# A change to a kernel

A Trainium2 kernel in raw Bass. Each change is traced through the code before it is run; then its result is given, and at the end why.

## The inputs

From the reference program:

~~~python
D_MODEL = 1024
BATCH = 1
SEQ = 128
DEPTH = 1
DEC_BATCH = 1
DEC_SEQ = 1024
PAST_LEN = 256
GRID_W = 64
W_A = 256
W_B = 256
W_C = 512
HEAD_C = 64
H_C = W_C // HEAD_C
D_MIX = W_A + W_B + W_C
CONV_A = 3
CONV_B = 31
LORA_W = 64
LORA_A = 64
N_DIR = 2
OFF_B = 4 * W_A
OFF_C = OFF_B + 3 * W_B
SHIFT_W = 3 * W_C + N_DIR * LORA_W + N_DIR * LORA_A
OFF_G = OFF_C + SHIFT_W
D_IN = OFF_G + W_C
RMS_EPS = 1e-6
LN_EPS = 1e-5
GN_EPS = 64e-5
kernel_name = "hybrid_conv_rwkv7_flow_step"
_drawn_inputs = setup_inputs
def setup_inputs(seed: int = 0) -> dict:
    key = jax.random.key(seed)
    ks = jax.random.split(key, 32)
    nrm = lambda i, shape, s: jax.random.normal(ks[i], shape, jnp.float32) * s
    L = DEPTH
    return {
        'x_prompt': nrm(0, (BATCH, SEQ, D_MODEL), 1.0),
        'x_sample': nrm(1, (DEC_BATCH, DEC_SEQ, D_MODEL), 1.0),
        'c': nrm(2, (DEC_BATCH, D_MODEL), 1.0),
        'state_rwkv': nrm(3, (DEC_BATCH, DEPTH, N_DIR, H_C, HEAD_C, HEAD_C), 0.3),
        'c_ctx': nrm(4, (D_MODEL,), 1.0),
        'ada_w': nrm(5, (L, D_MODEL, 3 * D_MODEL), 0.5 * D_MODEL ** -0.5),
        'ada_b': nrm(6, (L, 3 * D_MODEL), 0.02),
        'g_pre': 1.0 + nrm(7, (L, D_MODEL), 0.05),
        'g_post': 1.0 + nrm(8, (L, D_MODEL), 0.05),
        'w_in': nrm(9, (L, D_MODEL, D_IN), D_MODEL ** -0.5),
        'conv_a': nrm(10, (L, CONV_A, W_A), CONV_A ** -0.5),
        'conv_b': nrm(11, (L, CONV_B, W_B), CONV_B ** -0.5),
        'conv_b_bias': nrm(12, (L, W_B), 0.02),
        'ln_b_g': 1.0 + nrm(13, (L, W_B), 0.05),
        'ln_b_b': nrm(14, (L, W_B), 0.02),
        'mu': jax.random.uniform(ks[15], (L, SHIFT_W), jnp.float32, 0.1, 0.9),
        'w0': jax.random.uniform(ks[16], (L, N_DIR, W_C), jnp.float32, -4.0, 1.0),
        'w2': nrm(17, (L, N_DIR, LORA_W, W_C), 0.1 * LORA_W ** -0.5),
        'a0': nrm(18, (L, N_DIR, W_C), 0.5),
        'a2': nrm(19, (L, N_DIR, LORA_A, W_C), 0.1 * LORA_A ** -0.5),
        'k_k': 0.85 + nrm(20, (L, W_C), 0.05),
        'k_a': 1.0 + nrm(21, (L, W_C), 0.05),
        'r_k': nrm(22, (L, H_C, HEAD_C), 0.1),
        'gn_g': 1.0 + nrm(23, (L, W_C), 0.05),
        'gn_b': nrm(24, (L, W_C), 0.02),
        'w_out': nrm(25, (L, D_MIX, D_MODEL), D_MIX ** -0.5),
    }
def setup_inputs(seed=0):
    import zlib
    import numpy as np
    out = dict(_drawn_inputs(seed))
    spreads = {}
    factors = {'state_rwkv': 7.734,
     'g_post': 3.986,
     'conv_b_bias': 8.0,
     'ln_b_g': 8.0,
     'ln_b_b': 49.869,
     'w2': 4.072,
     'gn_g': 5.306,
     'gn_b': 24.182}
    for name, (base, spread) in spreads.items():
        noise = np.random.default_rng([zlib.crc32(name.encode()), seed]).standard_normal(out[name].shape)
        drawn = base * np.exp(spread * noise) if base else spread * noise
        out[name] = __import__('jax').numpy.asarray(drawn.astype(out[name].dtype))
    for name, factor in factors.items():
        out[name] = (out[name] * factor).astype(out[name].dtype)
    return out
~~~

## The kernel

This version passes the check below. Parts that the changes do not touch are left out, as marked.

~~~python
from contextlib import ExitStack
import concourse.bass as bass
from concourse import mybir
ALU = mybir.AluOpType
ACT = mybir.ActivationFunctionType
F32 = mybir.dt.float32
P = 128
D_MODEL = 1024
KT = D_MODEL // P
SEQ, DEC_SEQ = 128, 1024
GRID_W = 64
ROWS = DEC_SEQ // GRID_W
TP, TS = 2, 132
W = TS + DEC_SEQ + 2
NB = 3
NC = W // NB
D_MIX = 1024
CONV_A, CONV_B = 3, 31
HEAD = 64
# ... lines 20 to 22 left out
UNROLL = 4
# ... lines 24 to 27 left out
for _name, _rows in (("c_ctx", 8), ("c", 8), ("g_pre", 8), ("conv_b_bias", 2), ("ln_b_g", 2), ("ln_b_b", 2),
                     ("mu", 14), ("w0", 8), ("a0", 8), ("k_k", 4), ("k_a", 4), ("r_k", 4), ("gn_g", 4),
                     ("gn_b", 4), ("conv_a", 6)):
# ... lines 31 to 34 left out
PIECES = [("u2", 5), ("u1", 4), ("gb", 6), ("xa", 0), ("cg", 2), ("bg", 1), ("ga", 3),
          ("mix", 7), ("mix", 8), ("mix", 9), ("mix", 10), ("mix", 11), ("mix", 12), ("mix", 13),
          ("gc", 14), ("gc", 15)]
TILES = [kind for kind, _ in PIECES for _ in range(2)]
MIX0 = TILES.index("mix")
MIXES = TILES.count("mix")
GC0 = TILES.index("gc")
# ... lines 42 to 47 stand in the diff
                       conv_a, conv_b, conv_b_bias, ln_b_g, ln_b_b, mu, w0, w2, a0, a2, k_k, k_a,
                       r_k, gn_g, gn_b, w_out, y_prompt, y_sample, new_state):
    ctx = ExitStack()
    with ctx:
        def sb(name, *shape):
            return ctx.enter_context(nc.sbuf_tensor(name, [P, *shape], F32))
# ... lines 54 to 59 stand in the diff
        q = hT[:, 4:8, :]
        zc = sb("zc", 18, W)
        rT, kT, vT, kkT = (zc[:, 4 * n:4 * n + 4, :] for n in range(4))
        lwT, laT = zc[:, 16, :], zc[:, 17, :]
        zflat = zc[:, :, :].rearrange("p a w -> p (a w)")
        xtok = zflat[:, 0:9 * D_MODEL].rearrange("p (i d) -> p i d", i=9)
# ... lines 66 to 70 left out
        smod = sb("smod", 16)
# ... lines 72 to 76 left out
        epst = sb("epst", 4)
        lvl = sb("lvl", LEVELS, P)
        eye = sb("eye", P)
        heads = sb("heads", P)
# ... lines 81 to 84 left out
        def carve(start=0):
            at = [start]
            def take(*shape):
                n = 1
                for s in shape:
                    n *= s
                v = arena[:, at[0]:at[0] + n]
                at[0] += n
                assert at[0] <= ARENA, at[0]
                if len(shape) == 1:
                    return v
                names = "abcd"[:len(shape)]
                return v.rearrange(f"p ({' '.join(names)}) -> p {' '.join(names)}",
                                   **{names[i]: shape[i] for i in range(len(shape))})
# ... lines 99 to 101 left out
        def col(name, i):
            return cols(name)[:, i:i + 1]
# ... lines 104 to 150 left out
        take = carve()
        ring = take(RING, PIECE)
        T = take(10, W)
        va, vb = T[:, 0, 0:P], T[:, 0, P:2 * P]
# ... lines 155 to 160 stand in the diff
        part1 = ExitStack()
        def sem1(name):
            s = part1.enter_context(nc.semaphore(name))
            sems1.append(s.num)
            return s
        sems1 = []
        s_vec = sem1("vectors_landed")
        s_w2 = sem1("lora_landed")
        s_x = [sem1(f"x_landed_{i}") for i in range(3)]
# ... lines 170 to 175 stand in the diff
        s_act = sem1("act_chain")
        s_vt = sem1("vectors_transposed")
        s_vc = sem1("vectors_copied")
        s_tm = sem1("tanh_of_modulation")
# ... lines 180 to 190 left out
        s_z = sem1("tile_projected")
# ... lines 192 to 230 left out
        with nc.Block() as block:
            @block.sync
            def _(sp):
                def flat(a):
                    names = "abcd"[:len(a.shape)]
                    return a if len(names) == 1 else a.rearrange(f"{' '.join(names)} -> ({' '.join(names)})")
                given = {"c_ctx": c_ctx, "c": c, "g_pre": g_pre, "conv_b_bias": conv_b_bias, "ln_b_g": ln_b_g,
                         "ln_b_b": ln_b_b, "mu": mu, "w0": w0, "a0": a0, "k_k": k_k, "k_a": k_a, "r_k": r_k,
                         "gn_g": gn_g, "gn_b": gn_b, "conv_a": conv_a}
                for name, (r0, n) in VEC_ROWS.items():
                    sp.dma_start(va[r0:r0 + n, :], flat(given[name]).rearrange("(r p) -> r p", p=P)).then_inc(s_vec, 16)
                sp.dma_start(vb[0:N_CB, :], conv_b.rearrange("a j (h p) -> (a j h) p", p=P)).then_inc(s_vec, 16)
# ... lines 243 to 271 stand in the diff
            @block.gpsimd
            def _(pool):
                n_pool = [0]
                def link(ins):
                    n_pool[0] += 1
                    ins.then_inc(s_pool, 1)
                    pool.wait_ge(s_pool, n_pool[0])
                link(pool.memset(blocks, 1.0))
                for l in range(7):
                    b = 1 << l
                    m = blocks[:, l, :].rearrange("p (n b) -> p n b", b=b)
                    link(pool.affine_select(out=m, in_=m, compare_op=ALU.is_ge, fill=0.0, base=0,
                                            pattern=[[-b, P // b], [0, b]], channel_multiplier=1))
                    link(pool.affine_select(out=m, in_=m, compare_op=ALU.is_ge, fill=0.0, base=b - 1,
                                            pattern=[[b, P // b], [0, b]], channel_multiplier=-1))
# ... lines 287 to 292 left out
                for n, (sign, base) in enumerate(((1, -1), (1, 0), (-1, -1), (-1, 0))):
                    link(pool.affine_select(out=triw[:, n, :], in_=triw[:, n, :], compare_op=ALU.is_ge, fill=0.0,
                                            base=base, pattern=[[sign, P]], channel_multiplier=-sign))
# ... lines 296 to 306 left out
                for m in range(MIXES):
# ... lines 308 to 311 left out
                    pool.tensor_tensor(T[:, 2 + m % 2, 1:W - 1], raw[:, 0:W - 2], raw[:, 2:W], ALU.add).then_inc(s_sum, 1)
            @block.scalar
            def _(act):
# ... lines 315 to 321 left out
                act.activation(small[:, 18:34], vec[:, 0:16], ACT.Tanh, scale=0.5).then_inc(s_tm, 1)
                for i in range(9):
                    if i in (0, 1, 5):
                        act.wait_ge(s_x[(0, 1, 5).index(i)], 16)
                    if i:
                        act.wait_ge(s_ss, i)
                    act.activation(junk, xtok[:, i, :], ACT.Square, accum_out=ss[:, i:i + 1]).then_inc(s_ss, 1)
                act.wait_ge(s_ms, 1)
                act.activation(ss, ss, ACT.Sqrt).then_inc(s_sd, 1)
                act.wait_ge(s_sc, 1)
                for n in range(0, len(HT_BANKS), 2):
                    k, at, w, _, s = HT_BANKS[n]
                    act.wait_ge(s_xt, n + 1)
                    act.activation(hT[:, k, at:at + w], ps[:, n % 4, 0:w], ACT.Identity,
                                   bias=shf[:, k, s:s + 1], scale=scl[:, k, s:s + 1]).then_inc(s_ha, 1)
                def kk_norm(m):
                    act.wait_ge(s_kk, m + 1)
                    act.activation(T[:, 0, :], kkT[:, m, :], ACT.Square).then_inc(s_kq, 1)
                    for n in range(NB):
                        act.wait_ge(s_ks, NB * m + n + 1)
                        if n == 0 and m:
                            act.wait_ge(s_kn, m)
# ... lines 344 to 349 stand in the diff
                        act.activation(T[:, 2:4, cut], T[:, 0:2, cut], ACT.Square).then_inc(s_lq, 1)
                        act.wait_ge(s_lv, n + 1)
                        act.activation(T[:, 8, cut], ps[:, 7, 0:NC], ACT.Sqrt, bias=epst[:, 1:2]).then_inc(s_ls, 1)
                    for g in range(2):
                        act.wait_ge(s_lr, g + 1)
                        act.activation(T[:, 2 + g, :], T[:, g, :], ACT.Tanh, scale=0.5).then_inc(s_lt, 1)
                for j, kind in enumerate(TILES):
                    h, z = j % 2, zbanks(j)
                    if kind in ("u2", "gb", "ga", "gc", "xa", "mix"):
                        act.wait_ge(s_z, j + 1)
                    if kind == "u2":
                        act.activation(as3(T[:, h, :]), z, ACT.Tanh, scale=0.5).then_inc(s_th, 1)
                    elif kind == "gb":
                        act.activation(as3(T[:, 6 + h, :]), z, ACT.Tanh, scale=0.5).then_inc(s_th, 1)
                    elif kind == "xa":
                        act.activation(as3(vT[:, h, :]), z, ACT.Copy).then_inc(s_xa, 1)
                    elif kind == "ga":
                        act.activation(as3(vT[:, 2 + h, :]), z, ACT.Tanh, scale=0.5).then_inc(s_th, 1)
                    elif kind == "mix":
# ... lines 369 to 372 left out
                        act.activation(as3(T[:, 8 + m % 2, :]), z, ACT.Copy).then_inc(s_raw, 1)
                    elif kind == "gc":
# ... lines 375 to 377 left out
                        act.activation(as3(T[:, 4 + i, :]), z, ACT.Tanh, scale=0.5).then_inc(s_th, 1)
# ... lines 379 to 386 left out
            def _(pe):
# ... lines 388 to 392 left out
                mods = smod[:, :].rearrange("p (s k) -> p k s", k=KT)
# ... lines 394 to 410 left out
                def layer_norm():
                    pe.wait_ge(s_cv, 2)
                    for n in range(NB):
                        cut = slice(n * NC, (n + 1) * NC)
# ... lines 415 to 417 left out
                        pe.matmul(ps[:, 6, 0:NC], ones[:, :], T[:, 5, cut], start=False, stop=True).then_inc(s_lm, 1)
# ... lines 419 to 422 left out
                        pe.matmul(ps[:, 7, 0:NC], ones[:, :], T[:, 3, cut], start=False, stop=True).then_inc(s_lv, 1)
                def kk_norm(m):
                    pe.wait_ge(s_kq, m + 1)
                    for n in range(NB):
                        if n == 2:
                            pe.wait_ge(s_kd, NB * m + 1)
                        elif m:
                            pe.wait_ge(s_kd, NB * m)
                        pe.matmul(ps[:, 6 + n % 2, 0:NC], heads[:, :], T[:, 0, n * NC:(n + 1) * NC],
                                  start=True, stop=True).then_inc(s_ks, 1)
                pe.wait_ge(s_const, 2)
                pe.wait_ge(s_w2, 32)
# ... lines 435 to 441 stand in the diff
                    if j >= 2:
                        pe.wait_ge(*read_by(j - 2))
                    for b in range(NB):
                        for k in range(KT):
# ... lines 446 to 451 stand in the diff
                        kk_norm(j - MIX0 - 5)
            @block.vector
            def _(dve):
                n_dve = [0]
                def link(ins):
                    n_dve[0] += 1
                    ins.then_inc(s_dve, 1)
                    dve.wait_ge(s_dve, n_dve[0])
# ... lines 460 to 466 left out
                dve.tensor_scalar(omu[:, :], cols("mu"), -1.0, 1.0, ALU.mult, ALU.add)
                dve.wait_ge(s_tm, 1)
                link(dve.scalar_tensor_tensor(out=smod[:, :], in0=small[:, 18:34], scalar=1.0, in1=vec[:, 0:16],
                                              op0=ALU.add, op1=ALU.mult))
                dve.tensor_scalar(smod[:, :], smod[:, :], 0.5, None, ALU.mult).then_inc(s_smod, 1)
                dve.wait_ge(s_ss, 9)
                dve.tensor_scalar(ss, ss, 1.0 / D_MODEL, RMS_EPS, ALU.mult, ALU.add).then_inc(s_ms, 1)
                dve.wait_ge(s_sd, 1)
                link(dve.reciprocal(rs, ss))
# ... lines 476 to 482 stand in the diff
                dve.tensor_copy(shf[:, :, :], cols4[:, 0:KT, :])
                dve.scalar_tensor_tensor(out=scl[:, :, :], in0=cols4[:, KT:, :], scalar=1.0,
                                         in1=cols("g_pre").unsqueeze(2).to_broadcast([P, KT, 2]),
                                         op0=ALU.add, op1=ALU.mult).then_inc(s_sc, 1)
                dve.wait_ge(s_sc, 1)
                for n in range(1, len(HT_BANKS), 2):
                    k, at, w, _, s = HT_BANKS[n]
                    dve.wait_ge(s_xt, n + 1)
                    dve.tensor_scalar(hT[:, k, at:at + w], ps[:, n % 4, 0:w], scl[:, k, s:s + 1], shf[:, k, s:s + 1],
                                      ALU.mult, ALU.add).then_inc(s_hd, 1)
                def conv_taps(g, first, last):
                    x, o = T[:, 2 + g, :], T[:, 4 + g, :]
# ... lines 495 to 523 left out
                def layer_norm():
                    for n in range(NB):
                        cut = slice(n * NC, (n + 1) * NC)
                        dve.wait_ge(s_lm, n + 1)
                        dve.tensor_tensor(T[:, 0:2, cut], T[:, 4:6, cut],
                                          ps[:, 6, 0:NC].unsqueeze(1).to_broadcast([P, 2, NC]), ALU.subtract).then_inc(s_lx, 1)
# ... lines 530 to 533 left out
                    for g in range(2):
                        dve.tensor_scalar(T[:, g, :], T[:, g, :], col("ln_b_g", g), col("ln_b_b", g),
                                          ALU.mult, ALU.add).then_inc(s_lr, 1)
                    for g in range(2):
                        dve.wait_ge(s_lt, g + 1)
                        link(dve.scalar_tensor_tensor(out=T[:, 2 + g, :], in0=T[:, 2 + g, :], scalar=1.0, in1=T[:, g, :],
                                                      op0=ALU.add, op1=ALU.mult))
                        dve.scalar_tensor_tensor(out=T[:, 6 + g, :], in0=T[:, 2 + g, :], scalar=0.25, in1=T[:, 6 + g, :],
                                                 op0=ALU.mult, op1=ALU.mult).then_inc(s_yb, 1)
                def kk_norm(m):
                    dve.wait_ge(s_kd, NB * (m + 1))
                    link(dve.reciprocal(T[:, 1, :], T[:, 1, :]))
                    dve.tensor_tensor(kkT[:, m, :], kkT[:, m, :], T[:, 1, :], ALU.mult).then_inc(s_kn, 1)
# ... lines 547 to 552 stand in the diff
                        dve.wait_ge(s_th, h + 1)
                        dve.scalar_tensor_tensor(out=as3(T[:, 2 + h, :]), in0=as3(T[:, h, :]), scalar=1.0, in1=z,
                                                 op0=ALU.add, op1=ALU.mult).then_inc(s_glu, 1)
                        dve.wait_ge(s_glu, h + 1)
                        conv_taps(h, 0, 12)
                    elif kind == "gb":
                        dve.wait_ge(s_th, 3 + h)
                        dve.scalar_tensor_tensor(out=as3(T[:, 6 + h, :]), in0=as3(T[:, 6 + h, :]), scalar=1.0, in1=z,
                                                 op0=ALU.add, op1=ALU.mult).then_inc(s_gb, 1)
                        conv_taps(0, 12 + 10 * h, 22 + 9 * h)
                    elif kind == "cg":
                        dve.wait_ge(s_xa, h + 1)
                        dve.tensor_tensor(as3(vT[:, h, :]), as3(vT[:, h, :]), z, ALU.mult).then_inc(s_cx, 1)
# ... lines 566 to 572 left out
                    elif kind == "ga":
# ... lines 574 to 577 left out
                        dve.tensor_tensor(kkT[:, h, :], kkT[:, h, :], vT[:, 2 + h, :], ALU.mult).then_inc(s_ya, 1)
# ... lines 579 to 600 left out
        take = carve()
# ... lines 602 to 632 left out
        with nc.Block() as block:
            @block.vector
            def _(dve):
                dve.memset(hT[:, :, :], 0.0)
                for d in DIRS:
                    dve.memset(Ub[d], 0.0)
                    dve.memset(SU[d], 0.0)
                dve.memset(ls, 0.0)
                dve.memset(keep, 1.0).then_inc(s_set, 1)
                dve.wait_ge(s_set, 1)
                dve.memset(keep.rearrange("p (n c) -> p n c", c=C)[:, :, 0:1], 0.0)
# ... lines 644 to 648 left out
        def steps(solve, prepare, start=0):
# ... lines 650 to 653 left out
            with nc.Block() as block:
                @block.scalar
                def _(act):
# ... lines 657 to 749 left out
                def _(pe):
# ... lines 751 to 878 left out
                def _(pool):
                    n_pool = [0]
                    def link(ins):
                        n_pool[0] += 1
                        ins.then_inc(l_pool, 1)
                        pool.wait_ge(l_pool, n_pool[0])
                    def mask_level(d, l):
                        return pool.tensor_tensor(Um[d], Ub[d], lvl[:, l, :].unsqueeze(1).to_broadcast([P, PAIRS, P]), ALU.mult)
                    for t in range(N):
                        so, pr = solve[t], prepare[t]
                        def next_level(d, l):
                            pool.wait_ge(l_P[d], 5 * t + l - 1)
                            mask_level(d, l).then_inc(l_um[d], 1)
                        def b_keys(d):
                            if so:
                                pool.wait_ge(l_kt[d], 2 * t + 2)
                            pool.wait_ge(l_a, t + 1)
                            pool.tensor_tensor(GL[d][:, :, 0, :], chunk(kkT, pr[d]), av[:, :, d], ALU.mult).then_inc(l_b, 1)
                        def bonus_keys(d):
                            pool.wait_ge(l_kd, 2 * t + d + 1)
                            link(pool.tensor_tensor(kd[:, d], kd[:, d], chunk(rT, pr[d]), ALU.mult))
                            pool.tensor_tensor(chunk(q, pr[d]), chunk(q, pr[d]), kd[:, d], ALU.add).then_inc(l_q, 1)
                            pool.wait_ge(l_q, 2 * t + d + 1)
                        if so:
                            for l in (2, 3):
                                for d in DIRS:
                                    next_level(d, l)
                        if pr:
                            b_keys(0)
                            b_keys(1)
                        if so:
                            for l in (4, 5):
                                for d in DIRS:
                                    next_level(d, l)
                        if pr:
                            bonus_keys(0)
                            bonus_keys(1)
                            for d in DIRS:
                                if so:
                                    pool.wait_ge(l_P[d], 5 * t + 5)
                                pool.wait_ge(l_u[d], 2 * t + 2)
                                mask_level(d, 0).then_inc(l_um0[d], 1)
                            for d in DIRS:
                                pool.wait_ge(l_Y0[d], t + 1)
                                mask_level(d, 1).then_inc(l_um0[d], 1)
                @block.vector
                def _(dve):
                    n_dve = [0]
                    def link(ins):
                        n_dve[0] += 1
                        ins.then_inc(l_dve, 1)
                        dve.wait_ge(l_dve, n_dve[0])
# ... lines 931 to 1070 left out
        PC, SC = SEQ // C, DEC_SEQ // C
# ... lines 1072 to 1076 left out
        with nc.Block() as block:
            @block.sync
            def _(sp):
                sp.wait_ge(s_sz, 1)
                for d in DIRS:
                    for g in range(2):
                        r = slice(64 * g, 64 * g + 64)
                        sp.dma_start(stin[d].rearrange("p (a k) -> p a k", a=PAIRS)[r, :, r], state_in[d, g]).then_inc(s_sl, 16)
                sp.wait_ge(s_sc2, 1)
                for d in DIRS:
                    for g in range(2):
                        r = slice(64 * g, 64 * g + 64)
                        sp.dma_start(state_out[d, g], sout[d][r, :, r]).then_inc(s_ns, 16)
                sp.wait_ge(s_ns, 64)
            @block.tensor
            def _(pe):
                for d in DIRS:
                    for a in range(PAIRS):
                        last = pe.transpose(pairs(d, P)[:, a, :], SU[d][:, 0, a].rearrange("p b c -> p (b c)"), eye[:, :])
                last.then_inc(s_so, 1)
                pe.wait_ge(s_sl, 64)
                for d in DIRS:
                    for a in range(PAIRS):
                        last = pe.transpose(pairs(2 + d, P)[:, a, :], stin[d][:, P * a:P * a + P], eye[:, :])
                last.then_inc(s_st, 1)
            @block.vector
            def _(dve):
                dve.memset(stin[0], 0.0)
                dve.memset(stin[1], 0.0).then_inc(s_sz, 1)
                dve.wait_ge(s_so, 1)
                dve.tensor_copy(sout[0], pairs(0, P))
                dve.tensor_copy(sout[1], pairs(1, P)).then_inc(s_sc2, 1)
                dve.wait_ge(s_st, 1)
                for d in DIRS:
                    dve.tensor_copy(SU[d][:, 0].rearrange("p a b c -> p a (b c)"), pairs(2 + d, P))
        with nc.Fori(0, SC // UNROLL - 1) as i:
            at = [first_columns(TS, SC, UNROLL * i + n) for n in range(UNROLL + 1)]
            steps(at[:-1], at[1:])
        last = [first_columns(TS, SC, n) for n in range(SC - UNROLL, SC)]
# ... lines 1116 to 1158 stand in the diff
        s_st2 = [sem(f"output_stored_{i}") for i in range(XO)]
        with nc.Block() as block:
            @block.sync
            def _(sp):
                def store(i):
# ... lines 1164 to 1180 stand in the diff
                    sp.dma_start(xr[:, i % XO, :], x_prompt[0] if i == 0 else x_sample[0, P * (i - 1):P * i, :]).then_inc(s_xr[i % XO], 16)
                    if i >= XO - 1:
                        store(i - XO + 1)
                for i in range(9 - XO + 1, 9):
# ... lines 1185 to 1306 stand in the diff
_OUTS = [(1, SEQ, D_MODEL), (1, DEC_SEQ, D_MODEL), (1, 1, 2, 8, 64, 64)]
def kernel(**inputs):
    import numpy as _np
    import concourse.bacc as _bacc
# ... lines 1311 to 1323 left out
~~~

## The check

Each version is built for the chip and then run in the instruction-level simulator with its race detector on. The run must end, and the outputs must be finite and agree with the reference within bounds. A version can fail by a data race, a semaphore race, a deadlock, NaN or inf, wrong values, a read of memory that it has not written, or a refusal by the build. The simulator fills memory that was never written with NaN and refuses most reads of bytes that still belong to an earlier tile. The race detector takes semaphore waits and drains, with what follows from them, as order. Queue order serves between TensorE's matmuls and transposes, except in the row-tile case below; on another engine it does not order a compute instruction's write after an earlier compute instruction's read, whatever the distance. It also counts as data races, when nothing orders them, two engines on one PSUM bank and 32-partition quadrant, reads included; two matmuls from different row tiles of one tiling mode into one bank and quadrant; and two Pool instructions in which different Q7 cores both read or both write the same 16 partitions, the cores being counted from each operand's start partition. A wait on an engine's compute instruction covers its earlier compute instructions. Most reads of SBUF or PSUM bytes last written under another tensor's name are refused, padding included.

## Change 1, to the kernel above

~~~diff
--- before.py
+++ after.py
@@ -42,6 +42,9 @@
 RING = 3
 PIECE = 2048
 N_ADA = KT
+GATE_AFTER = 5
+LOADS = [("ada", k) for k in range(KT)] + [("z", n) for n in range(GATE_AFTER)] + \
+        [("gate", k) for k in range(KT // 2)] + [("z", n) for n in range(GATE_AFTER, len(PIECES))]
 HT_BANKS = [(k, TP, P, 0, 0) for k in range(KT)] + \
            [(k, TS + 512 * g, 512, 1 + 4 * g, 1) for g in range(2) for k in range(KT)]
 def hybrid_step_kernel(nc, x_prompt, x_sample, c, state_rwkv, c_ctx, ada_w, ada_b, g_pre, g_post, w_in,
@@ -54,6 +57,7 @@
         def sem(name):
             return ctx.enter_context(nc.semaphore(name))
         ps = ctx.enter_context(nc.psum_tensor("ps", [P, 8, 512], F32))
+        gate_dram = nc.dram_tensor("gate_scratch", [2, D_MODEL], F32, kind="Internal").ap()
         mix_dram = nc.dram_tensor("mix_scratch", [8, P, W], F32, kind="Internal").ap()
         hT = sb("hT", KT, W)
         y = hT[:, 0:4, :]
@@ -155,6 +159,7 @@
         junk = T[:, 1, 0:D_MODEL]
         spare = T[:, 2:6, :].rearrange("p a w -> p (a w)")
         row, adab = spare[0:2, 0:2048], spare[0:2, 2048:4096]
+        grow, gpost = T[0:2, 8, 0:D_MODEL], T[0:2, 9, 0:D_MODEL]
         blocks = T[:, 6, 0:7 * P].rearrange("p (l j) -> p l j", l=7)
         triw = T[:, 7, 0:4 * P].rearrange("p (l j) -> p l j", l=4)
         ss, rs = small[:, 0:9], small[:, 9:18]
@@ -170,6 +175,9 @@
         s_adab = sem1("ada_b_landed")
         s_wl = [sem1(f"weights_landed_{i}") for i in range(RING)]
         s_wu = sem1("weights_used")
+        s_gu = sem1("gate_weights_used")
+        s_gr = sem1("gate_row_ready")
+        s_gst = sem1("gate_row_stored")
         s_const = sem1("constants_built")
         s_pool = sem1("pool_chain")
         s_dve = sem1("dve_chain")
@@ -243,29 +251,36 @@
                 def spill(first, tiles, ready, count, spilled):
                     sp.wait_ge(ready, count)
                     sp.dma_start(mix_dram[first:first + 2].rearrange("m p w -> p m w"), tiles).then_inc(spilled, 16)
-                for n in range(N_ADA + len(PIECES)):
+                for n, (kind, k) in enumerate(LOADS):
                     if n >= RING:
-                        last = n - RING
-                        if last < N_ADA:
-                            sp.wait_ge(s_wu, last + 1)
-                        else:
-                            sp.wait_ge(s_z, 2 * (last - N_ADA + 1))
+                        before, m = LOADS[n - RING]
+                        used, per = {"ada": (s_wu, 1), "gate": (s_gu, 1), "z": (s_z, 2)}[before]
+                        sp.wait_ge(used, per * (m + 1))
                     slot = ring[:, n % RING, :]
-                    if n < N_ADA:
-                        sp.dma_start(slot, ada_w[0, n * P:(n + 1) * P, 0:2048]).then_inc(s_wl[n % RING], 16)
+                    if kind == "ada":
+                        sp.dma_start(slot, ada_w[0, k * P:(k + 1) * P, 0:2048]).then_inc(s_wl[n % RING], 16)
+                    elif kind == "gate":
+                        sp.dma_start(slot.rearrange("p (k n) -> p k n", k=2),
+                                     ada_w[0, 2 * k * P:2 * (k + 1) * P, 2048:3072].rearrange("(k p) n -> p k n", p=P)).then_inc(s_wl[n % RING], 16)
                     else:
-                        at = 256 * PIECES[n - N_ADA][1]
+                        at = 256 * PIECES[k][1]
                         sp.dma_start(slot.rearrange("p (k n) -> p k n", k=KT),
                                      w_in[0, :, at:at + 256].rearrange("(k p) n -> p k n", p=P)).then_inc(s_wl[n % RING], 16)
                     if n == 0:
                         for s in range(2):
                             sp.dma_start(adab[s:s + 1, :], ada_b[:, 0:2048]).then_inc(s_adab, 16)
-                    if n == N_ADA + MIX0 // 2 + RING:
+                            sp.dma_start(grow[s:s + 1, :], ada_b[:, 2048:3072]).then_inc(s_adab, 16)
+                            sp.dma_start(gpost[s:s + 1, :], g_post).then_inc(s_adab, 16)
+                    if (kind, k) == ("z", GATE_AFTER + 1):
+                        sp.wait_ge(s_gr, 1)
+                        sp.dma_start(gate_dram, grow).then_inc(s_gst, 16)
+                    if (kind, k) == ("z", MIX0 // 2 + RING):
                         spill(0, kkT[:, 0:2, :], s_ya, 2, s_sa)
-                    if n == N_ADA + MIX0 // 2 + RING + 1:
+                    if (kind, k) == ("z", MIX0 // 2 + RING + 1):
                         spill(2, T[:, 6:8, :], s_yb, 2, s_sb)
                 spill(4, T[:, 4:6, :], s_gc, 2, s_sg)
                 spill(6, T[:, 6:8, :], s_gc, 4, s_sg)
+                sp.wait_ge(s_gst, 16)
                 sp.wait_ge(s_sg, 32)
                 sp.wait_ge(s_sa, 16)
                 sp.wait_ge(s_sb, 16)
@@ -344,6 +359,7 @@
                         act.activation(T[:, 1, n * NC:(n + 1) * NC], ps[:, 6 + n % 2, 0:NC], ACT.Sqrt,
                                        bias=epst[:, 2:3]).then_inc(s_kd, 1)
                 def layer_norm():
+                    act.wait_ge(s_gst, 16)
                     for n in range(NB):
                         cut = slice(n * NC, (n + 1) * NC)
                         act.wait_ge(s_lx, n + 1)
@@ -435,7 +451,7 @@
                 pe.wait_ge(s_ha, 12)
                 pe.wait_ge(s_hd, 12)
                 for j in range(len(TILES)):
-                    n = N_ADA + j // 2
+                    n = LOADS.index(("z", j // 2))
                     slot = ring[:, n % RING, :].rearrange("p (k n) -> p k n", k=KT)
                     if j % 2 == 0:
                         pe.wait_ge(s_wl[n % RING], 16 * (n // RING + 1))
@@ -446,6 +462,17 @@
                             last = pe.matmul(ps[:, NB * (j % 2) + b, 0:NC], slot[:, k, P * (j % 2):P * (j % 2) + P],
                                              hT[:, k, NC * b:NC * (b + 1)], start=(k == 0), stop=(k == KT - 1))
                     last.then_inc(s_z, 1)
+                    if j == 2 * GATE_AFTER - 1:
+                        for k in range(KT):
+                            n = LOADS.index(("gate", k // 2))
+                            if k % 2 == 0:
+                                pe.wait_ge(s_wl[n % RING], 16 * (n // RING + 1))
+                            for b in range(2):
+                                at = D_MODEL * (k % 2) + 512 * b
+                                last = pe.matmul(ps[0:2, 6 + b, :], mods[:, k, :], ring[:, n % RING, at:at + 512],
+                                                 start=(k == 0), stop=(k == KT - 1))
+                            if k % 2:
+                                last.then_inc(s_gu, 1)
                     if j == MIX0:
                         layer_norm()
                     if MIX0 + 5 <= j <= MIX0 + 8:
@@ -476,7 +503,7 @@
                 for i in range(9):
                     dve.tensor_scalar(xtok[:, i, :], xtok[:, i, :], rs[:, i:i + 1], None, ALU.mult).then_inc(s_xn, 1)
                 dve.wait_ge(s_wu, KT)
-                dve.wait_ge(s_adab, 32)
+                dve.wait_ge(s_adab, 96)
                 dve.tensor_tensor(row, ps[0:2, 0:4, :].rearrange("p b n -> p (b n)"), adab, ALU.add).then_inc(s_row, 1)
                 dve.wait_ge(s_at, 1)
                 cols4 = ps[:, 4, 0:32].rearrange("p (m s) -> p m s", s=2)
@@ -547,6 +574,10 @@
                 for j, kind in enumerate(TILES):
                     h, z = j % 2, zbanks(j)
                     i = j - TILES.index(kind)
+                    if j == 2 * GATE_AFTER + 1:
+                        dve.wait_ge(s_gu, KT // 2)
+                        link(dve.tensor_tensor(grow, ps[0:2, 6:8, :].rearrange("p b n -> p (b n)"), grow, ALU.add))
+                        dve.tensor_tensor(grow, grow, gpost, ALU.mult).then_inc(s_gr, 1)
                     if kind in ("u1", "gb", "cg", "bg", "ga", "gc"):
                         dve.wait_ge(s_z, j + 1)
                     if kind == "u1":
@@ -1116,43 +1147,41 @@
         steps(last, last[1:] + [None])
         take = carve()
         gt = take(4, W)
-        sq, sd = take(W), take(W)
+        sq = take(2, NC)
+        sd = take(2, NC)
         XO = 3
         xr = take(XO, D_MODEL)
+        gout = take(2, D_MODEL)
         gg = take(2, D_MODEL)
-        grow, gb2, gpr = take(D_MODEL), take(D_MODEL), take(D_MODEL)
-        sel = take(2, P)
         jk = take(D_MODEL)
         yab = kkT
         wo = zflat[:, 0:8 * D_MODEL].rearrange("p (k n) -> p k n", k=8)
-        gwf = zflat[:, 12 * W:12 * W + 4 * D_MODEL].rearrange("p (k n) -> p k n", k=4)
-        def gt2(i):
-            return gt.rearrange("p a w -> p (a w)")[:, D_MODEL * (i % 2):D_MODEL * (i % 2) + D_MODEL]
         ss2, rs2 = small[:, 0:9], small[:, 9:18]
+        BLOCKS = [(a, slice(b * NC, (b + 1) * NC)) for b in range(NB) for a in range(4)]
+        NBL = len(BLOCKS)
+        GT_PARTS = [slice(b * NC, (b + 1) * NC) for b in range(NB)]
+        first_col = [TP if i == 0 else TS + P * (i - 1) for i in range(9)]
+        needs = [4 * ((at + P - 1) // NC + 1) for at in first_col]
         s_gl = sem("gate_c_landed")
         s_wo = sem("w_out_landed")
         s_ab = sem("branches_landed")
-        s_gw = sem("gate_weights_landed")
-        s_gv = sem("gate_vectors_landed")
-        s_gm = sem("gate_multiplied")
-        s_gr = sem("gate_row_ready")
-        s_gbc = sem("gate_broadcast")
-        s_gcp = sem("gate_copied")
-        s_sel = sem("selectors_ready")
-        s_yc = sem("yc_ready")
+        s_gg = sem("gate_rows_landed")
         f_dve = sem("final_dve_chain")
         f_pm = sem("gn_mean_summed")
         f_xc = sem("gn_centred")
         f_sq = sem("gn_squared")
         f_pv = sem("gn_variance_summed")
         f_sd = sem("gn_deviation_ready")
+        f_n = sem("gn_normalised")
+        f_af = sem("gn_scaled")
+        f_bo = sem("gn_bonus_added")
+        f_yc = sem("yc_ready")
         f_bq = sem("bonus_scaled")
         f_pb = sem("bonus_summed")
-        f_bd = sem("bonus_read")
+        f_bd = sem("bonus_ready")
         s_xr = [sem(f"residual_landed_{i}") for i in range(XO)]
         s_o = sem("output_multiplied")
         s_oq = sem("output_squared")
-        s_om = sem("output_mean_square")
         s_os = sem("output_deviation_ready")
         s_og = sem("output_gated")
         s_or = sem("output_ready")
@@ -1164,17 +1193,13 @@
                     sp.wait_ge(s_or, i + 1)
                     sp.dma_start(y_prompt[0] if i == 0 else y_sample[0, P * (i - 1):P * i, :],
                                  xr[:, i % XO, :]).then_inc(s_st2[i % XO], 16)
-                sp.dma_start(gt, mix_dram[4:8].rearrange("m p w -> p m w")).then_inc(s_gl, 16)
-                for g in range(2):
-                    if g:
-                        sp.wait_ge(s_gm, 1)
-                    sp.dma_start(gwf, ada_w[0, 512 * g:512 * g + 512, 2048:3072].rearrange("(k p) n -> p k n", p=P)).then_inc(s_gw, 16)
-                sp.dma_start(wo, w_out[0].rearrange("(k p) n -> p k n", p=P)).then_inc(s_wo, 16)
-                for s in range(2):
-                    sp.dma_start(gb2[s:s + 1, :], ada_b[:, 2048:3072]).then_inc(s_gv, 16)
-                    sp.dma_start(gpr[s:s + 1, :], g_post).then_inc(s_gv, 16)
-                sp.wait_ge(s_gm, 2)
-                sp.dma_start(yab, mix_dram[0:4].rearrange("m p w -> p m w")).then_inc(s_ab, 16)
+                for n, cut in enumerate(GT_PARTS):
+                    sp.dma_start(gt[:, :, cut], mix_dram[4:8, :, cut].rearrange("m p w -> p m w")).then_inc(s_gl, 16)
+                    sp.wait_ge(s_gl, 16 * (n + 1))
+                    if n == 0:
+                        sp.dma_start(yab, mix_dram[0:4].rearrange("m p w -> p m w")).then_inc(s_ab, 16)
+                        sp.dma_start(wo, w_out[0].rearrange("(k p) n -> p k n", p=P)).then_inc(s_wo, 16)
+                sp.dma_start(gg, gate_dram[:, :].unsqueeze(0).to_broadcast([P, 2, D_MODEL])).then_inc(s_gg, 16)
                 for i in range(9):
                     if i >= XO:
                         sp.wait_ge(s_st2[i % XO], 16 * (i // XO))
@@ -1185,122 +1210,128 @@
                     store(i)
                 for i in range(XO):
                     sp.wait_ge(s_st2[i], 16 * 3)
-            @block.gpsimd
-            def _(pool):
-                pool.memset(sel[0:2], 1.0).then_inc(s_sel, 1)
-                pool.wait_ge(s_sel, 1)
-                pool.affine_select(out=sel[0:2], in_=sel[0:2], compare_op=ALU.is_equal, fill=0.0, base=0,
-                                   pattern=[[-1, 2], [0, P]], channel_multiplier=1).then_inc(s_sel, 1)
             @block.tensor
             def _(pe):
-                mods = smod[:, :].rearrange("p (s k) -> p k s", k=KT)
-                for k in range(KT):
-                    if k % 4 == 0:
-                        pe.wait_ge(s_gw, 16 * (k // 4 + 1))
-                    for b in range(2):
-                        last = pe.matmul(ps[0:2, b, :], mods[:, k, :], gwf[:, k % 4, 512 * b:512 * b + 512],
-                                         start=(k == 0), stop=(k == KT - 1))
-                    if k % 4 == 3:
-                        last.then_inc(s_gm, 1)
-                n = 0
-                for a in range(4):
-                    for b in range(NB):
-                        cut = slice(b * NC, (b + 1) * NC)
-                        if n:
-                            pe.wait_ge(f_xc, n)
-                        pe.matmul(ps[:, 2, 0:NC], heads[:, :], y[:, a, cut], start=True, stop=True).then_inc(f_pm, 1)
-                        pe.wait_ge(f_bq, a + 1)
-                        if n:
-                            pe.wait_ge(f_bd, n)
-                        pe.matmul(ps[:, 4, 0:NC], heads[:, :], q[:, a, cut], start=True, stop=True).then_inc(f_pb, 1)
-                        pe.wait_ge(f_sq, n + 1)
-                        if n:
-                            pe.wait_ge(f_sd, n)
-                        pe.matmul(ps[:, 3, 0:NC], heads[:, :], sq[:, cut], start=True, stop=True).then_inc(f_pv, 1)
-                        n += 1
-                pe.wait_ge(s_gr, 1)
-                pe.wait_ge(s_sel, 2)
-                for s in range(2):
-                    if s:
-                        pe.wait_ge(s_gcp, 1)
-                    for b in range(2):
-                        last = pe.matmul(ps[:, 6 + b, :], sel[0:2, s, :], grow[0:2, 512 * b:512 * b + 512], start=True, stop=True)
-                    last.then_inc(s_gbc, 1)
-                pe.wait_ge(s_wo, 16)
-                pe.wait_ge(s_ab, 16)
-                pe.wait_ge(s_yc, 4)
-                for i in range(9):
-                    at = TP if i == 0 else TS + P * (i - 1)
-                    if i >= 3:
-                        pe.wait_ge(s_og, i - 2)
-                    for b in range(2):
-                        for k in range(8):
-                            src = yab[:, k, at:at + P] if k < 4 else y[:, k - 4, at:at + P]
-                            last = pe.matmul(ps[:, 2 * (i % 3) + b, :], src, wo[:, k, 512 * b:512 * b + 512],
+                def mean_and_bonus(n):
+                    a, cut = BLOCKS[n]
+                    if n:
+                        pe.wait_ge(f_xc, n)
+                    pe.matmul(ps[:, 4, 0:NC], heads[:, :], y[:, a, cut], start=True, stop=True).then_inc(f_pm, 1)
+                    pe.wait_ge(f_bq, min(n, 3) + 1)
+                    if n:
+                        pe.wait_ge(f_bd, n)
+                    pe.matmul(ps[:, 5, 0:NC], heads[:, :], q[:, a, cut], start=True, stop=True).then_inc(f_pb, 1)
+                def variance(n):
+                    pe.wait_ge(f_sq, n + 1)
+                    if n >= 2:
+                        pe.wait_ge(f_sd, n - 1)
+                    pe.matmul(ps[:, 6 + n % 2, 0:NC], heads[:, :], sq[:, n % 2, :], start=True, stop=True).then_inc(f_pv, 1)
+                def output(i):
+                    if i == 0:
+                        pe.wait_ge(s_ab, 16)
+                        pe.wait_ge(s_wo, 16)
+                    pe.wait_ge(f_yc, needs[i])
+                    at = first_col[i]
+                    if i >= 2:
+                        pe.wait_ge(s_og, i - 1)
+                    for k in range(8):
+                        src = yab[:, k, at:at + P] if k < 4 else y[:, k - 4, at:at + P]
+                        for b in range(2):
+                            last = pe.matmul(ps[:, 2 * (i % 2) + b, :], src, wo[:, k, 512 * b:512 * b + 512],
                                              start=(k == 0), stop=(k == 7))
                     last.then_inc(s_o, 1)
+                after = {6: [0], 8: [1]}
+                for n in range(NBL):
+                    mean_and_bonus(n)
+                    if n:
+                        variance(n - 1)
+                    for i in after.get(n, []):
+                        output(i)
+                variance(NBL - 1)
+                for i in range(2, 9):
+                    output(i)
             @block.scalar
             def _(act):
-                n = 0
-                for a in range(4):
+                def bonus_keys(a):
                     act.activation(q[:, a, :], q[:, a, :], ACT.Copy, scale=col("r_k", a)).then_inc(f_bq, 1)
-                    for b in range(NB):
-                        cut = slice(b * NC, (b + 1) * NC)
-                        act.wait_ge(f_xc, n + 1)
-                        act.activation(sq[:, cut], y[:, a, cut], ACT.Square).then_inc(f_sq, 1)
-                        act.wait_ge(f_pv, n + 1)
-                        act.activation(sd[:, cut], ps[:, 3, 0:NC], ACT.Sqrt, bias=epst[:, 3:4], scale=1.0 / HEAD).then_inc(f_sd, 1)
-                        n += 1
-                for i in range(9):
+                def deviation(n):
+                    act.wait_ge(f_pv, n + 1)
+                    if n >= 2:
+                        act.wait_ge(f_n, n - 1)
+                    act.activation(sd[:, n % 2, :], ps[:, 6 + n % 2, 0:NC], ACT.Sqrt, bias=epst[:, 3:4], scale=1.0 / HEAD).then_inc(f_sd, 1)
+                def affine(n):
+                    a, cut = BLOCKS[n]
+                    act.wait_ge(f_n, n + 1)
+                    act.activation(y[:, a, cut], y[:, a, cut], ACT.Identity, bias=col("gn_b", a), scale=col("gn_g", a)).then_inc(f_af, 1)
+                def mean_square(i):
+                    b = 2 * (i % 2)
                     act.wait_ge(s_o, i + 1)
-                    b = 2 * (i % 3)
                     act.activation(jk, ps[:, b:b + 2, :].rearrange("p b n -> p (b n)"), ACT.Square,
                                    accum_out=ss2[:, i:i + 1]).then_inc(s_oq, 1)
                     act.wait_ge(s_oq, i + 1)
                     act.activation(ss2[:, i:i + 1], ss2[:, i:i + 1], ACT.Sqrt, bias=epst[:, 0:1], scale=1.0 / D_MODEL).then_inc(s_os, 1)
+                bonus_keys(0)
+                for n in range(NBL + 2):
+                    if n < NBL:
+                        a, cut = BLOCKS[n]
+                        if n < 3:
+                            bonus_keys(n + 1)
+                        act.wait_ge(f_xc, n + 1)
+                        if n >= 2:
+                            act.wait_ge(f_pv, n - 1)
+                        act.activation(sq[:, n % 2, :], y[:, a, cut], ACT.Square).then_inc(f_sq, 1)
+                    if 1 <= n <= NBL:
+                        deviation(n - 1)
+                    if n >= 2:
+                        affine(n - 2)
+                for i in range(9):
+                    mean_square(i)
+            @block.gpsimd
+            def _(pool):
+                for n, (a, cut) in enumerate(BLOCKS):
+                    pool.wait_ge(f_af, n + 1)
+                    pool.wait_ge(f_bd, n + 1)
+                    pool.tensor_tensor(y[:, a, cut], y[:, a, cut], vT[:, a, cut], ALU.add).then_inc(f_bo, 1)
             @block.vector
             def _(dve):
-                n_dve = [0]
-                def link(ins):
-                    n_dve[0] += 1
-                    ins.then_inc(f_dve, 1)
-                    dve.wait_ge(f_dve, n_dve[0])
-                dve.wait_ge(s_gm, 2)
-                dve.wait_ge(s_gv, 64)
-                link(dve.tensor_tensor(grow[0:2, :], ps[0:2, 0:2, :].rearrange("p b n -> p (b n)"), gb2[0:2, :], ALU.add))
-                dve.tensor_tensor(grow[0:2, :], grow[0:2, :], gpr[0:2, :], ALU.mult).then_inc(s_gr, 1)
-                dve.wait_ge(s_gl, 16)
-                n = 0
-                for a in range(4):
-                    for b in range(NB):
-                        cut = slice(b * NC, (b + 1) * NC)
-                        dve.wait_ge(f_pm, n + 1)
-                        dve.scalar_tensor_tensor(out=y[:, a, cut], in0=ps[:, 2, 0:NC], scalar=-1.0 / HEAD, in1=y[:, a, cut],
-                                                 op0=ALU.mult, op1=ALU.add).then_inc(f_xc, 1)
-                        dve.wait_ge(f_pb, n + 1)
-                        dve.tensor_tensor(vT[:, a, cut], vT[:, a, cut], ps[:, 4, 0:NC], ALU.mult).then_inc(f_bd, 1)
-                        dve.wait_ge(f_sd, n + 1)
-                        link(dve.reciprocal(sd[:, cut], sd[:, cut]))
-                        link(dve.tensor_tensor(y[:, a, cut], y[:, a, cut], sd[:, cut], ALU.mult))
-                        n += 1
-                    link(dve.tensor_scalar(y[:, a, :], y[:, a, :], col("gn_g", a), col("gn_b", a), ALU.mult, ALU.add))
-                    link(dve.tensor_tensor(y[:, a, :], y[:, a, :], vT[:, a, :], ALU.add))
-                    dve.scalar_tensor_tensor(out=y[:, a, :], in0=gt[:, a, :], scalar=0.5, in1=y[:, a, :],
-                                             op0=ALU.mult, op1=ALU.mult).then_inc(s_yc, 1)
-                for s in range(2):
-                    dve.wait_ge(s_gbc, s + 1)
-                    dve.tensor_copy(gg[:, s, :], ps[:, 6:8, :].rearrange("p b n -> p (b n)")).then_inc(s_gcp, 1)
+                def centre(n):
+                    a, cut = BLOCKS[n]
+                    dve.wait_ge(f_pm, n + 1)
+                    dve.scalar_tensor_tensor(out=y[:, a, cut], in0=ps[:, 4, 0:NC], scalar=-1.0 / HEAD, in1=y[:, a, cut],
+                                             op0=ALU.mult, op1=ALU.add).then_inc(f_xc, 1)
+                    dve.wait_ge(f_pb, n + 1)
+                    dve.tensor_tensor(vT[:, a, cut], vT[:, a, cut], ps[:, 5, 0:NC], ALU.mult).then_inc(f_bd, 1)
+                def normalise(n):
+                    a, cut = BLOCKS[n]
+                    dve.wait_ge(f_sd, n + 1)
+                    dve.reciprocal(sd[:, n % 2, :], sd[:, n % 2, :]).then_inc(f_dve, 1)
+                    dve.wait_ge(f_dve, n + 1)
+                    dve.tensor_tensor(y[:, a, cut], y[:, a, cut], sd[:, n % 2, :], ALU.mult).then_inc(f_n, 1)
+                def gate(n):
+                    a, cut = BLOCKS[n]
+                    dve.wait_ge(f_bo, n + 1)
+                    dve.wait_ge(s_gl, 16 * (n // 4 + 1))
+                    dve.scalar_tensor_tensor(out=y[:, a, cut], in0=gt[:, a, cut], scalar=0.5, in1=y[:, a, cut],
+                                             op0=ALU.mult, op1=ALU.mult).then_inc(f_yc, 1)
+                for n in range(NBL + 3):
+                    if n < NBL:
+                        centre(n)
+                    if 1 <= n <= NBL:
+                        normalise(n - 1)
+                    if n >= 3:
+                        gate(n - 3)
+                dve.wait_ge(s_gg, 16)
                 for i in range(9):
-                    b, slot = 2 * (i % 3), i % XO
+                    b, slot = 2 * (i % 2), i % XO
                     dve.wait_ge(s_os, i + 1)
-                    link(dve.reciprocal(rs2[:, i:i + 1], ss2[:, i:i + 1]))
-                    dve.wait_ge(s_gcp, 2)
-                    dve.scalar_tensor_tensor(out=gt2(i), in0=ps[:, b:b + 2, :].rearrange("p b n -> p (b n)"),
+                    dve.reciprocal(rs2[:, i:i + 1], ss2[:, i:i + 1]).then_inc(f_dve, 1)
+                    dve.wait_ge(f_dve, NBL + i + 1)
+                    dve.scalar_tensor_tensor(out=gout[:, i % 2, :], in0=ps[:, b:b + 2, :].rearrange("p b n -> p (b n)"),
                                              scalar=rs2[:, i:i + 1], in1=gg[:, min(i, 1), :],
                                              op0=ALU.mult, op1=ALU.mult).then_inc(s_og, 1)
                     dve.wait_ge(s_og, i + 1)
                     dve.wait_ge(s_xr[slot], 16 * (i // XO + 1))
-                    dve.tensor_tensor(xr[:, slot, :], xr[:, slot, :], gt2(i), ALU.add).then_inc(s_or, 1)
+                    dve.tensor_tensor(xr[:, slot, :], xr[:, slot, :], gout[:, i % 2, :], ALU.add).then_inc(s_or, 1)
 _INS = ["x_prompt", "x_sample", "c", "state_rwkv", "c_ctx", "ada_w", "ada_b", "g_pre", "g_post", "w_in",
         "conv_a", "conv_b", "conv_b_bias", "ln_b_g", "ln_b_b", "mu", "w0", "w2", "a0", "a2", "k_k", "k_a",
         "r_k", "gn_g", "gn_b", "w_out"]
~~~

### Trace

1. The diff in order.
 - Header: `GATE_AFTER = 5` and `LOADS`, 8 ada, z0–z4, 4 gate, z5–z15.
 - New DRAM tensor `gate_dram` [2, 1024].
 - New views `grow` = T[0:2, 8, 0:1024] and `gpost` = T[0:2, 9, 0:1024].
 - New part-1 semaphores `s_gu`, `s_gr`, `s_gst`.
 - SP loop rewritten over `LOADS`; `s_adab` now gets six DMAs; the gate row is stored after load z6; a closing wait on `s_gst`.
 - ACT `layer_norm` waits for `s_gst`.
 - PE: slot number from `LOADS.index`, and gate matmuls into banks 6, 7 after j = 9.
 - DVE: `s_adab` 96, and gate add and multiply at j = 11.
 - Final phase: new arena layout, blocks of 386 columns, new semaphores, `gt` in three parts, `gg` loaded from DRAM, Pool now adds the bonus, ACT does the affine, outputs alternate between two bank pairs.

2. Ring loads. Numbers: ada n = 0–7, z0–z4 n = 8–12, gate n = 13–16, z5 n = 17, z6 n = 18, z15 n = 27.
 - n = 13 waits for z2, `s_z` 6. n = 15 waits for z4, `s_z` 10. n = 16 waits for gate0, `s_gu` 1. n = 19 waits for gate3, `s_gu` 4. n = 20 waits for z5, `s_z` 12.
 - PE's wait for gate0 is `s_wl[1]` at 16*(13//3+1) = 80. Slot 1 loads are n = 1, 4, 7, 10, 13, five of them, so 80 means all landed.
 - Each reload follows the use of the former content, so no two loads of one semaphore are in flight together.
 - The slot view holds k then n, and `at = 1024*(k%2) + 512*b` ends at 2048. The widths fit.

3. Can SP's wait for `s_gr` hang? It stands after the issue of z6. DVE at j = 11 needs j = 10 finished, hence z5 (n = 17), already issued. `s_gu` 4 needs gate3 (n = 16), also issued. PE places the gate matmuls before j = 10. DVE tests `s_gu` before `s_z` 12. No link of the chain needs z7, so the cycle does not exist.

4. PSUM in part 1. The gate writes `ps[0:2, 6 + b, :]`, two separate banks, each with its own start at k = 0. Tiles use banks 0–5. The h^T step ended under `s_ha` 12 and `s_hd` 12, which cover earlier ACT and DVE readers. Does `layer_norm` on PE overwrite bank 6 before DVE read it? It runs after j = 14, whose `read_by(12)` guards the ga tile. The left-out table names the semaphore; DVE's ga step waits for `s_z` and its increment follows j = 11 in its queue. A wait on it therefore covers the gate add. PE's own `s_cv` wait comes on top.

5. Bytes of T rows 8 and 9. The DMAs at n = 0 write both rows on both partitions; DVE waits for `s_adab` 96 = 6*16, the full total, so mixed completions do no harm. DVE adds one PSUM operand with one SBUF operand, links, then multiplies and signals `s_gr`. SP waits, stores `grow`, and `s_gst` reaches 16. The printed later writer of row 8 is ACT's `T[:, 8, cut]`, after `act.wait_ge(s_gst, 16)`. Row 9 is written by the mix copy with m = 1. Where `layer_norm` is called on ACT is left out. The m = 0 copy also writes row 8, which the deviation occupies, so the call fits only before it. The left-out conv and bg lines could touch rows 8 or 9; no printed line does.

6. Does the spill schedule shift? `("z", 10)` and `("z", 11)` are the same pieces as the former n = 18 and 19. The `s_ya` and `s_yb` conditions keep their meaning.

7. Final arena: 4632 + 772 + 772 + 3072 + 2048 + 2048 + 1024 = 14368 elements, against 16420 before. `wo` covers zflat 0–8191; vT starts at 9264 and kkT at 13896. No overlap, and the removed `gwf` was the only reason `yab` waited for `s_gm`.

8. DMA side. Each part of `gt` is followed by a wait for its own total, 16, 32, 48; DVE asks `16 * (n // 4 + 1)`, and n // 4 is b because b is the outer loop. `gg` reads `gate_dram` with a repeated source, which the Trainium skill's DMA page allows (only repeated destinations are dangerous). The store had completed under SP's `s_gst` wait in part 1. `gg` row 0 is the context row, as `mods` orders it.

9. Group norm dependencies.
 - n = 0: PE mean to bank 4, DVE centres after `f_pm` 1, bonus needs `f_bq` 1.
 - `min(n, 3) + 1` gives 1, 2, 3, 4 for a = 0..3 and stays 4 when b = 1 brings a = 0 back.
 - `sq` slot at n = 2: ACT waits `f_pv` 1, variance(0) done. `sd` slot in deviation(2): waits `f_n` 1, normalise(0) done. Bank 6 in variance(2): waits `f_sd` 1, deviation(0) done.
 - At n = 11 the same waits are `f_pv` 10, `f_n` 10, `f_sd` 10; each names block 9.

10. Same-engine hazards on y. ACT's affine write after its own Square read: that read led to `f_sq`, PE, `f_pv`, which ACT waited for. DVE's normalise after its centre: `f_xc`, ACT, `f_sd`. DVE's gate after its normalise: `f_n`, ACT, `f_af`, Pool, `f_bo`. Pool reads vT after `f_bd` n+1. All Pool operands start at partition 0 in SBUF, so each core keeps its own partitions. `f_dve` reaches 12 in the norm, then 13 for i = 0, matching `NBL + i + 1`.

11. Can the skewed loops deadlock? PE order: mean0, mean1, var0, mean2, var1. ACT trip 1 waits `f_xc` 2 and then `f_pv` 1; both are available. DVE trip 2: centre2 follows norm0, which needs deviation(0) from ACT trip 1. Output(0) follows var(5) on PE and needs `f_yc` 4, gate(3) on DVE trip 6. That trip needs mean6 and `f_sd` 6 from var5, both ahead of the output, and affine(3) from ACT trip 5. Output(1) needs only 4 as well. The tail: var(11) precedes output(2), and ACT and DVE drain with trips 12–14. It advances.

12. Columns for outputs: i = 0 reads 2–129, needs 4; i = 1 reads 132–259, needs 4; i = 2 ends at 387, needs 8; i = 8 ends at 1155, needs 12. Every column is gated.

13. Output banks. i = 2 reuses banks 0, 1 after `s_og` 1; that DVE read itself followed `s_os` 1, so ACT's reads are covered. `gout[:, i % 2]` is rewritten at i = 2 after the add of i = 0 read it: the wait on `f_dve` 15 is met by a reciprocal issued after that add, and so covers it. `jk` is rewritten only after ACT's own `s_oq` wait. The xr ring keeps its store waits.

14. Arithmetic: centre, divide by deviation, scale and bias, bonus, half gate, as before; the gate row is still (mods·w + b)·g_post. Weighing: no fault was found on printed lines. The riskiest new access is the parking of `grow` and `gpost` in T rows 8 and 9 through part 1, closed for printed writers by `act.wait_ge(s_gst, 16)`; the left-out conv lines remain the residual doubt. The forecast is a pass.

Verdict before the run: it passes the check (chance of passing: 87 in 100).

### Result

The version passed the check.

## Why change 1 passed

A near version failed with a semaphore race:

~~~text
SemaphoreRace: Pool (I-1909) clears semaphore 175:gate_row_stored from 16 to 0 but is not ordered after these increments of it, which may then land after it:
  SP (I-110) (incremented it to 16)
~~~

From that version to this one:

~~~diff
--- before.py
+++ after.py
@@ -281,4 +281,5 @@
                 spill(4, T[:, 4:6, :], s_gc, 2, s_sg)
                 spill(6, T[:, 6:8, :], s_gc, 4, s_sg)
+                sp.wait_ge(s_gst, 16)
                 sp.wait_ge(s_sg, 32)
                 sp.wait_ge(s_sa, 16)
@@ -359,4 +360,5 @@
                                        bias=epst[:, 2:3]).then_inc(s_kd, 1)
                 def layer_norm():
+                    act.wait_ge(s_gst, 16)
                     for n in range(NB):
                         cut = slice(n * NC, (n + 1) * NC)
~~~

The easiest place to break is the gate row's trip to DRAM. `sp.dma_start(gate_dram, grow).then_inc(s_gst, 16)` starts a transfer that reads `T[0:2, 8, 0:D_MODEL]` and raises a part-1 semaphore. Nothing in part 1 consumes `gate_dram`, so only explicit waits can order its completion.

The near version lacked both `sp.wait_ge(s_gst, 16)` and `act.wait_ge(s_gst, 16)`. Its message says that Pool (I-1909) clears `gate_row_stored` from 16 to 0, unordered after SP (I-110). In the passing version SP waits for 16 at the end of its block and ACT waits in `layer_norm`, so the increments have landed before the later clear. The clear itself and the code around it are left out. The message gives the deciding rule: a clear must be ordered after the increments. The DMA page adds that only the full 16 means that all data landed.

The ACT line also keeps the write to `T[:, 8, cut]` behind the DMA's read of `grow`. The message names neither that pair nor the later load of `gg` from `gate_dram`. Either wait alone is not run. Order elsewhere follows from counts such as `s_adab` 96 = 6*16.

The trace in hindsight. The forecast was right. Step 5 decided it for the bytes, by following `grow` to `s_gst` 16 before the ACT write; step 8 tied the DRAM store to SP's wait. The trace listed "a closing wait on `s_gst`" but never asked what clears the part-1 semaphores, which is what the near version broke. Step 4 rested on the left-out table behind `read_by`, and step 5 on the left-out place of ACT's `layer_norm` call and the left-out conv and bg lines. The pass settles those doubts for the checker; nothing was run on a chip.

To carry over. When a change adds a DMA whose result no instruction of the same phase consumes, check that some engine waits for its full count before its semaphore is cleared, its source bytes are rewritten and its destination is read.
